# A change to a kernel

A Trainium2 kernel in Tile. Each change is traced through the code before it is run; then its result is given, and at the end why.

## The inputs

From the reference program:

~~~python
D_MODEL = 1024
BATCH = 1
SEQ = 256
DEPTH = 2
N_MIXERS = 2
PLE_DIM = 256
FFN_HIDDEN = ((8 * D_MODEL // 3 + 255) // 256) * 256
DA_HEADS = 8
DA_HEAD_DIM = D_MODEL // (2 * DA_HEADS)
Q_BLOCK = 128
NA_HEADS = 16
NA_HEAD_DIM = D_MODEL // NA_HEADS
GRID_W = 64
NA_KR = 8
NA_KC = 16
NORM_EPS = 1e-6
SUBLN_EPS = 1e-5
N_HEADS = 16
HEAD_DIM = D_MODEL // N_HEADS
HD = N_HEADS * HEAD_DIM
D_FF = ((8 * D_MODEL + 3 * 256 - 1) // (3 * 256)) * 256
BLOCK_Q = 128
N_A = DEPTH // 2
N_B = DEPTH - N_A
EPS = 1e-6
_drawn_inputs = setup_inputs
def setup_inputs(seed=0):
    out = dict(first_inputs(seed))
    for name, value in second_inputs(seed + 1).items():
        if name != "x":
            out[name + "_2"] = value
    return out
def setup_inputs(seed=0):
    import zlib
    import numpy as np
    out = dict(_drawn_inputs(seed))
    spreads = {}
    factors = {'norm_ple': 5.791,
     'da_lambda_k1': 8.0,
     'da_lambda_q2': 8.0,
     'na_b_qkv': 3.836,
     'attn_norm_g_2': 2.789,
     'shared_norm_g_2': 3.397,
     'shared_b_f_2': 5.372,
     'shared_k_norm_g_2': 8.0,
     'fox_q_norm_g_2': 8.0,
     'ple_norm_g_2': 8.0}
    for name, (base, spread) in spreads.items():
        noise = np.random.default_rng([zlib.crc32(name.encode()), seed]).standard_normal(out[name].shape)
        drawn = base * np.exp(spread * noise) if base else spread * noise
        out[name] = __import__('jax').numpy.asarray(drawn.astype(out[name].dtype))
    for name, factor in factors.items():
        out[name] = (out[name] * factor).astype(out[name].dtype)
    return out
~~~

## The kernel

This version passes the check below. Parts that the changes do not touch are left out, as marked.

~~~python
import functools
import math
from contextlib import ExitStack
import concourse.bass as bass
import concourse.tile as tile
from concourse import mybir
from concourse.masks import make_identity
from concourse._compat import with_exitstack
F32 = mybir.dt.float32
F32R = mybir.dt.float32r
AF = mybir.ActivationFunctionType
ALU = mybir.AluOpType
AX = mybir.AxisListType
P = 128
S = 256
D = 1024
# ... lines 17 to 22 stand in the diff
BIG = 3.4e38
NEG = -1e30
LAM_INIT = 0.8 - 0.6 * math.exp(-0.3 * 0)
G_MIX, G_FFN, G_PLE, G_FIN = (0, 8), (16, 24), (32, 40), 48
G_ATT2, G_SH, G_FFN2, G_PLE2 = (56, 64), 72, (80, 88), (96, 104)
# ... lines 28 to 47 stand in the diff
            nc.scalar.activation(hi, src, AF.Identity, bias=bias),
            nc.vector.scalar_tensor_tensor(out=lo, in0=src, scalar=bias, in1=hi.bitcast(F32),
                                           op0=ALU.add, op1=ALU.subtract),
        )
    if scale is not None:
        return (
            nc.scalar.activation(hi, src, AF.Copy, scale=scale),
            nc.vector.scalar_tensor_tensor(out=lo, in0=src, scalar=scale, in1=hi.bitcast(F32),
                                           op0=ALU.mult, op1=ALU.subtract),
        )
    return (
        nc.scalar.activation(hi, src, AF.Copy),
        nc.vector.tensor_tensor(out=lo, in0=src, in1=hi.bitcast(F32), op=ALU.subtract),
    )
class Weights:
# ... lines 63 to 121 stand in the diff
    specs, C = [], {}
    def gain(i, k0):
        if i is None:
            return None
        def g(k):
            t = C["g_l2"] if i == G_L2 else gc[:, i : i + 8]
            return t[:, k0 + k : k0 + k + 1]
        return g
    def add(ap, cols, k0=0, k1=None, g=None):
        k1 = ap.shape[0] if k1 is None else k1
        for k in range(k0, k1, 4 * P):
            e = min(k1, k + 4 * P)
            specs.append(((e - k) // P, cols[1] - cols[0], [ap[k:e, cols[0] : cols[1]]],
                          gain(g, k // P)))
# ... lines 136 to 139 left out
    g512 = lambda i: (i * CG, i * CG + CG)
# ... lines 141 to 151 left out
        for cg in range(2):
            add(down, g512(cg))
        for cg in range(2):
# ... lines 155 to 161 left out
            i = l - 2
            wo = a["sb_w_o_2"][0] if i == 0 else a["fox_w_o_2"][0]
            gu = a["ffn_w_gu_2"][i]
            add_tail(wo, a["ple_w_proj_2"][i], (gu, 0), (gu, F), a["ffn_w_d_2"][i],
                     a["ple_w_gate_2"][i], G_FFN2[i], G_PLE2[i])
    def add256(ap, c, g):
        specs.append((8, 256, [ap[:, c : c + 256]], gain(g, 0)))
    for l in range(4):
# ... lines 170 to 191 stand in the diff
    h = []
    for t in range(2):
        ht = cst.tile([P, D], F32, tag=f"h{t}", name=f"h{t}")
        nc.scalar.dma_start(out=ht, in_=a["x"][0, t * P : (t + 1) * P, :])
        h.append(ht)
    gc = cst.tile([P, NG], F32, tag="gc", name="gc")
    nc.sync.dma_start(out=gc, in_=a["gains"])
    lrow = bp.tile([P, 4, 64], F32, tag="bias", name="lrow")
    nc.scalar.dma_start(out=lrow.rearrange("p a b -> p (a b)"),
                        in_=a["lam"].to_broadcast([P, 256]))
    W = Weights(nc, raw, whp, wlp, specs)
    mhalf = cst.tile([P, 8], F32, tag="mhalf", name="mhalf")
    nc.gpsimd.memset(mhalf, -0.5)
    cnt = [0]
    def nm(s):
        cnt[0] += 1
        return f"{s}_{cnt[0]}"
# ... lines 209 to 211 left out
    def utile(tag, shape, dt=F32):
        return up.tile(shape, dt, tag=tag, name=nm(tag), bufs=U_BUFS[tag])
    def pair(tag, shape):
        return utile(tag, shape, F32R), utile(tag, shape, F32R)
    def bank(tag):
        return psp.tile([P, 512], F32, tag=tag, name=nm("ps_" + tag), bufs=PS_BUFS[tag])
# ... lines 218 to 222 left out
    stile = lambda shape, dt=F32: st.tile(shape, dt, tag="st", name=nm("st"))
    small = lambda tag, n=1: sm.tile([P, 8], F32, tag=tag, name=nm(tag))[:, 0:n]
    split_out = functools.partial(split, nc)
    last_pow, last_mm = [None], [None]
    def power(v, n=1):
        return nc.gpsimd.tensor_tensor(out=v, in0=v, in1=mhalf[:, 0:n], op=ALU.pow)
    def norm_x(between=None):
        res = []
        bk = banks(["sc", "sc", "tr", "o"])
        for t in range(2):
            hi, lo = pair("x", [P, DC, P])
            for c4 in range(0, DC, 4):
# ... lines 235 to 238 left out
                for c in range(c4, c4 + 4, XP):
                    last = split_out(
# ... lines 241 to 243 left out
            if between:
                between(t, last)
        return res
    def rstd_of(t):
        r = rp.tile([P, 2], F32, tag="rs", name=nm("rs"))
        for cg in range(2):
            nc.scalar.activation(junk, h[t][:, cg * CG : (cg + 1) * CG], AF.Square,
                                 accum_out=r[:, cg : cg + 1])
        r0 = r[:, 0:1]
        nc.gpsimd.tensor_tensor(out=r0, in0=r0, in1=r[:, 1:2], op=ALU.add)
        nc.gpsimd.tensor_scalar(r0, r0, 1.0 / D, EPS, op0=ALU.mult, op1=ALU.add)
# ... lines 255 to 267 stand in the diff
        return tuple(y[:, k0 : k0 + n, t * P : (t + 1) * P] for y in x)
    mm3_banks, mm4_banks = banks(["mm"]), banks(["mm", "mm", "mm", "kt"])
    def project(x, n=CG, bk=mm3_banks, by_t=False):
        w = W.take(2)
        res = [next(bk)[:, 0:n] for _ in range(2)]
        order = [(k, t) for k in range(2) for t in range(2)]
# ... lines 274 to 305 stand in the diff
    def constants():
        def const(tag, n, fill):
            c = cst.tile([P, n], F32, tag=tag, name=tag)
            nc.gpsimd.memset(c, fill)
            return c
        def select(ap, n, base, cm, step, fill):
            nc.gpsimd.affine_select(
                out=ap, in_=ap, pattern=[[step, n]], compare_op=ALU.is_ge, fill=fill, base=base,
                channel_multiplier=cm,
            )
        nd = cst.tile([P, 384], F32, tag="nd", name="nd")
# ... lines 317 to 330 left out
        ones = const("ones", P, 1.0)
# ... lines 332 to 342 left out
        sub8 = cst.tile([P, 1], F32, tag="sub8", name="sub8")
# ... lines 344 to 352 left out
        gqk8 = cst.tile([P, 1], F32, tag="gqk8", name="gqk8")
# ... lines 354 to 356 left out
        bfrow = cst.tile([P, NH], F32, tag="bfrow", name="bfrow")
# ... lines 358 to 367 left out
        C.update(ndist=ndist, wmask=wmask, smask=smask, cmask=cmask, ones=ones, tri_le=tri_le, nlam=nlam, sub8=sub8, bq8=bq8, gqk8=gqk8, bfrow=bfrow, rep=rep, g_l2=g_l2)
# ... lines 369 to 371 left out
        b = bp.tile([P, 2, 6, 64], F32, tag="bias", name=nm("nb"))
        for r2 in range(2):
# ... lines 374 to 386 left out
    def evac_each(scale, bias=None):
        def f(r, b, c0):
            for c in range(2):
# ... lines 390 to 392 left out
                else:
                    i = bias[1] + c0 + c
                    nc.scalar.activation(r[:, c], src, AF.Identity, scale=scale,
                                         bias=bias[0][:, i : i + 1])
        return f
    etile = lambda: ep.tile([P, 2, S], F32, tag="e", name=nm("e"))
    attile = lambda: atp.tile([P, 2, S], F32, tag="at", name=nm("at"))
    def scores(q, k):
        bs = [bank("sc"), bank("sc")]
        for t in range(2):
            for j in range(2):
                r0 = 64 * j
# ... lines 405 to 408 left out
    def exp_rows(b, bias, e, mn, ss, scale=-1.0):
        nc.vector.tensor_tensor_reduce(out=e, in0=b, in1=bias, scale=scale, scalar=BIG,
                                       op0=ALU.add, op1=ALU.min, accum_out=mn)
        nc.scalar.activation(e, e, AF.Exp, bias=mn, scale=-1.0, accum_out=ss)
    def diff_chunk(hd, q, k, v, oT):
        slope = 2.0 ** (-(hd + 1))
        bs = scores(q, k)
        es = [etile(), etile()]
        mn, ss, rr, cf = small("mn", 4), small("ss", 4), small("rr", 4), small("cf", 2)
        for t in range(2):
            for m in range(2):
# ... lines 420 to 425 stand in the diff
        nc.vector.scalar_tensor_tensor(out=cf, in0=s2[:, :, 0], scalar=C["nlam"], in1=r2[:, :, 1],
                                       op0=ALU.mult, op1=ALU.mult)
        for t in range(2):
            e = es[t]
            nc.vector.scalar_tensor_tensor(out=e[:, 0], in0=e[:, 1], scalar=cf[:, t : t + 1],
                                           in1=e[:, 0], op0=ALU.mult, op1=ALU.add)
        yield
        bt = bank("tr")
        btv = bt.rearrange("p (k q) -> p k q", k=2)
        for t in range(2):
            for c in range(2):
                nc.tensor.transpose(btv[:, c, t * P : (t + 1) * P],
# ... lines 438 to 462 stand in the diff
        bs = scores(q, k)
        mn, ss, rr = small("mn", 4), small("ss", 4), small("rr", 4)
        es = [etile(), etile()]
        for j in range(2):
            for t in range(2):
                i = 2 * j + t
# ... lines 469 to 474 stand in the diff
                i = 2 * j + t
                nc.vector.tensor_scalar(es[j][:, t], es[j][:, t], rr[:, i : i + 1], None,
                                        op0=ALU.mult)
        yield
        bo = bank("o")
        for j in range(2):
            bt = bank("tr")
            btv = bt.rearrange("p (k q) -> p k q", k=2)
            for t in range(2):
                for c in range(2):
                    nc.tensor.transpose(btv[:, c, t * P : (t + 1) * P],
# ... lines 486 to 498 stand in the diff
            b = bank("sc")
            nc.tensor.matmul(b[:, 0:P], qj[:, 0:P], kj[:, 0:P], start=True, stop=True)
            nc.tensor.matmul(b[:, P:384], qj[:, P:S], kj, start=True, stop=True)
            dg = b.rearrange("p (x c) -> p x c", c=S)[:, :, 0:P]
            nc.vector.tensor_tensor(out=dg, in0=dg,
# ... lines 504 to 511 stand in the diff
                nc.vector.tensor_tensor_scan(out=rev, data0=rev,
# ... lines 513 to 519 stand in the diff
            hd = 2 * hp + j
            r0 = 64 * j
            bt = bank("tr")
            for x in range(3):
# ... lines 524 to 540 stand in the diff
                                 s.rearrange("p h d -> p (h d)"), AF.Square)
            r = small("r", nh)
# ... lines 543 to 572 stand in the diff
        for j in range(2):
            b = bank("sc")
            nc.tensor.matmul(b[:, 0:P], q[0:66, j, 0:P], k[0:66, j, 0:P], start=True, stop=True)
            nc.tensor.matmul(b[:, S : 2 * S], q[0:66, j, P:S], k[0:66, j], start=True, stop=True)
            i = 2 * j
            exp_rows(b[:, 0:P], C["cmask"][:, P:S], es[j][:, 0, 0:P], mn[:, i : i + 1],
# ... lines 579 to 584 stand in the diff
            nc.vector.tensor_scalar(e[:, 0, 0:P], e[:, 0, 0:P], rr[:, 2 * j : 2 * j + 1], None,
                                    op0=ALU.mult)
            nc.vector.tensor_scalar(e[:, 1], e[:, 1], rr[:, 2 * j + 1 : 2 * j + 2], None,
                                    op0=ALU.mult)
        yield
        bo = bank("o")
        for j in range(2):
            hd = 2 * hp + j
            e = es[j]
            bt = bank("tr")
            nc.tensor.transpose(bt[:, 0:P], e[:, 0, 0:P], ident)
            nc.tensor.transpose(bt[:, P:S], e[:, 1, 0:P], ident)
# ... lines 597 to 622 stand in the diff
            ps = bank("mm")[:, 0:NH]
            nc.tensor.matmul(ps, C["tri_le"], ls[t], start=True, stop=t == 0)
            if t == 1:
                nc.tensor.matmul(ps, C["ones"], ls[0], start=False, stop=True)
            f = cst.tile([P, NH], F32, tag=f"fc{t}", name=f"fc{t}")
            nc.vector.tensor_copy(f, ps)
            fc.append(f)
        return fc
    def load_p(p_ap):
        pr = pxp.tile([P, 2, S], F32, tag="pr", name=nm("pr"))
        px = pxp.tile([P, 2, 2, S], F32R, tag="px", name=nm("px"))
        keep = tc.keep_in_program_order
        keep(nc.gpsimd.dma_start(out=pr, in_=p_ap.rearrange("(k p) s -> p k s", p=P)))
        keep(nc.scalar.activation(px[:, 0], pr, AF.Copy))
        keep(nc.vector.tensor_tensor(out=px[:, 1], in0=pr, in1=px[:, 0].bitcast(F32),
                                     op=ALU.subtract))
        return px[:, 0], px[:, 1]
    def ple_proj(x):
        w = W.take(1)[0]
        pj = [utile("pj", [P, D]) for _ in range(2)]
# ... lines 643 to 649 stand in the diff
    def add_h(t, cg, src):
        d = h[t][:, cg * CG : (cg + 1) * CG]
        nc.vector.tensor_tensor(out=d, in0=src, in1=d, op=ALU.add)
    def ffn(x, rs, extra):
        aTs = []
        bk = banks(["tr", "sc", "o", "sc"])
        for grp in range(6):
            aT = pair("a" if grp < 4 else "o", [P, 4, S])
            if grp < 5:
                pg = project(x, bk=mm4_banks, by_t=grp == 0)
                pu = project(x, bk=mm4_banks)
# ... lines 661 to 666 left out
            for t in range(2):
# ... lines 668 to 675 left out
                dst = tuple(y[:, 0 : n // P, t * P : (t + 1) * P] for y in aT)
# ... lines 677 to 679 left out
        for cg in range(2):
            ps = [next(mm4_banks), next(mm4_banks)]
# ... lines 682 to 685 left out
            ws = W.take(3)
            for t in range(2):
# ... lines 688 to 690 left out
                add_h(t, cg, ps[t])
    def ple(pj, last):
        x = norm_x()
        rs = [rstd_of(t) for t in range(2)]
        for cg in range(2):
            for t, ps in enumerate(project(x, bk=mm4_banks, by_t=True)):
                s = stile([P, CG])
                nc.scalar.activation(s, ps, AF.Sigmoid, scale=rs[t])
                nc.vector.tensor_tensor(out=s, in0=s, in1=pj[t][:, cg * CG : (cg + 1) * CG],
                                        op=ALU.mult)
                add_h(t, cg, s)
# ... lines 702 to 707 stand in the diff
            gf = []
            for cg in range(2):
                gt = bp.tile([P, CG], F32, tag="bias", name=nm("gf"))
                nc.gpsimd.dma_start(out=gt, in_=a["norm_final"][:, cg * CG : (cg + 1) * CG]
                                    .to_broadcast([P, CG]))
                gf.append(gt)
            rs = []
            for t in range(2):
                r1 = rstd_of(t)
                for cg in range(2):
                    d = h[t][:, cg * CG : (cg + 1) * CG]
                    nc.vector.scalar_tensor_tensor(out=d, in0=d, scalar=r1, in1=gf[cg],
                                                   op0=ALU.mult, op1=ALU.mult)
                r2 = rstd_of(t)
                nc.gpsimd.tensor_tensor(out=r2, in0=r2, in1=r1, op=ALU.mult)
                rs.append(r2)
        elif l == 3:
            x = norm_x()
            rs = [rstd_of(t) for t in range(2)]
        elif l == 0:
            order = ExitStack()
            def after(ins):
                for i in ins:
                    order.enter_context(tc.issue_after(i.ins))
            def between(t, last):
                after(last)
                if t == 0:
                    W.fetch()
                    after(W.last)
            with order:
                x = norm_x(between)
                rs = [rstd_of(t) for t in range(2)]
# ... lines 740 to 748 stand in the diff
                ek, chunk = evac_copy(1.0), diff_chunk
            elif l == 1:
                eq = evac_each(scale=0.125, bias=(C["bq8"], 0))
                ek = evac_each(scale=1.0, bias=(gc, G_BNA + 8))
                chunk = na_chunk
# ... lines 754 to 826 stand in the diff
        def extra(grp):
            if l == 0 and grp < 4:
                with tc.issue_after(last_pow[0].ins):
                    na_bias_prepare(2 * grp)
                    na_bias_prepare(2 * grp + 1)
        ffn(x, rs, extra)
        ple(pj, l == 3)
# ... lines 834 to 869 left out
~~~

## The check

Each version is built for the chip and then run in the instruction-level simulator with its race detector on. The run must end, and the outputs must be finite and agree with the reference within bounds. A version can fail by a data race, a semaphore race, a deadlock, NaN or inf, wrong values, a read of memory that it has not written, or a refusal by the build. The simulator fills memory that was never written with NaN and refuses most reads of bytes that still belong to an earlier tile. Tile gives a tile its slot at its first write; tiles of one tag take their slots in the order in which the code first writes them, while other ready work may be reordered; a deadlock over slots is found when the kernel is built.

## Change 1, to the kernel above

~~~diff
--- before.py
+++ after.py
@@ -17,6 +17,7 @@
 F = 2816
 DC = D // P
 CG = 512
+LEAD = 8
 NH = 16
 EPS = 1e-6
 SUBLN_EPS = 1e-5
@@ -28,20 +29,24 @@
 G_SUB, G_BNA = 112, 113
 NG = G_BNA + 24
 G_L2 = -1
-class Pipeline:
-    def __init__(self, n):
-        self.n, self.open = n, []
-    def _finish(self):
-        for _ in self.open.pop(0):
-            pass
-    def add(self, gen):
-        next(gen)
-        self.open.append(gen)
-        if len(self.open) == self.n:
-            self._finish()
-    def end(self):
-        while self.open:
-            self._finish()
+class Flow:
+    def __init__(self, W):
+        self.at, self.todo, self.W = 0, [], W
+    def put(self, place, fn):
+        self.todo.append((place, len(self.todo), fn))
+    def later(self, groups, fn):
+        self.put(self.at + groups, fn)
+    def due(self, end=math.inf):
+        while self.todo and min(self.todo)[0] <= end:
+            first = min(self.todo)
+            self.todo.remove(first)
+            first[2]()
+    def run(self, gen):
+        for slots in gen:
+            self.at += 1
+            self.W.used += slots
+            self.W.fill(LEAD)
+            self.due(self.at)
 def split(nc, hi, lo, src, scale=None, bias=None):
     if bias is not None:
         return (
@@ -63,59 +68,68 @@
     def __init__(self, nc, raw, wh, wl, specs):
         self.nc, self.raw, self.wh, self.wl = nc, raw, wh, wl
         self.specs = specs
-        self.ready, self.i, self.n = [], 0, 0
+        self.ready, self.taken = [], 0
+        self.made = self.used = 0
+        self.pieces = self._pieces()
+    def _pieces(self):
+        nc = self.nc
+        for i, (nk, ncol, parts, gain) in enumerate(self.specs):
+            size, w = nk * ncol, min(ncol, CG)
+            t = self.raw.tile([P, 2048], F32, tag="raw", name=f"raw{i}")
+            tv = t[:, 0:size].rearrange("p (k n) -> p k n", k=nk)
+            c0 = 0
+            for ap in parts:
+                n = ap.shape[1]
+                step = nk if i else nk // 4
+                for k in range(0, nk, step):
+                    nc.sync.dma_start(
+                        out=tv[:, k : k + step, c0 : c0 + n],
+                        in_=ap[k * P : (k + step) * P, :].rearrange("(k p) n -> p k n", p=P),
+                    )
+                c0 += n
+            got, first = [], self.made
+            for a in range(0, size, w):
+                c = a % CG if w == 256 else 0
+                if c == 0:
+                    hi = self.wh.tile([P, CG], F32R, tag="wh", name=f"wh{i}_{a}")
+                    lo = self.wl.tile([P, CG], F32R, tag="wl", name=f"wl{i}_{a}")
+                got.append((hi[:, c : c + w], lo[:, c : c + w]))
+                self.last = split(nc, *got[-1], t[:, a : a + w], scale=gain and gain(a // ncol))
+                if c + w > 256:
+                    self.made += 1
+                    if a + w < size:
+                        yield
+            self.ready.append((got, first))
+            yield
+    def fill(self, n):
+        while self.made < self.used + n and next(self.pieces, self) is not self:
+            pass
     def fetch(self):
-        nc = self.nc
-        nk, ncol, parts, gain = self.specs[self.n]
-        i = self.n
-        self.n += 1
-        size = nk * ncol
-        t = self.raw.tile([P, 2048], F32, tag="raw", name=f"raw{i}")
-        hi = self.wh.tile([P, 2048], F32R, tag="wh", name=f"wh{i}")
-        lo = self.wl.tile([P, 2048], F32R, tag="wl", name=f"wl{i}")
-        tv = t[:, 0:size].rearrange("p (k n) -> p k n", k=nk)
-        c0 = 0
-        for ap in parts:
-            w = ap.shape[1]
-            step = nk if i else nk // 4
-            for k in range(0, nk, step):
-                nc.sync.dma_start(
-                    out=tv[:, k : k + step, c0 : c0 + w],
-                    in_=ap[k * P : (k + step) * P, :].rearrange("(k p) n -> p k n", p=P),
-                )
-            c0 += w
-        step = ncol if gain else 512
-        for a in range(0, size, step):
-            b = min(size, a + step)
-            w, h, l = t[:, a:b], hi[:, a:b], lo[:, a:b]
-            g = gain(a // ncol) if gain else None
-            self.last = split(nc, h, l, w, scale=g)
-        self.ready.append(
-            tuple(x[:, 0:size].rearrange("p (k n) -> p k n", k=nk) for x in (hi, lo))
-        )
-    def prefetch(self, n):
-        while self.n < len(self.specs) and self.n < self.i + n:
-            self.fetch()
+        n = len(self.ready)
+        while len(self.ready) == n:
+            next(self.pieces)
     def take(self, n=1):
-        self.prefetch(n)
-        got = self.ready[self.i : self.i + n]
-        self.ready[self.i : self.i + n] = [None] * n
-        self.i += n
-        return got
+        while len(self.ready) < self.taken + n:
+            next(self.pieces)
+        got = self.ready[self.taken : self.taken + n]
+        self.ready[self.taken : self.taken + n] = [None] * n
+        self.taken += n
+        self.used = max(self.used, got[0][1])
+        return [y[0] for y in got]
 @with_exitstack
 def two_blocks_kernel(ctx: ExitStack, tc: tile.TileContext, a: dict, out: bass.AP):
     nc = tc.nc
     PS = bass.MemoryType.PSUM
     pool = lambda name, bufs, **kw: ctx.enter_context(tc.tile_pool(name=name, bufs=bufs, **kw))
     cst = pool("cst", 1)
-    raw, whp, wlp = pool("raw", 3), pool("wh", 3), pool("wl", 3)
+    raw, whp, wlp = pool("raw", 2), pool("wh", 12), pool("wl", 12)
     up = pool("u", 4)
     pxp = pool("px", 1)
     st = pool("st", 5)
-    ep = pool("e", 4)
-    atp = pool("at", 2)
-    bp = pool("bias", 2)
-    sm = pool("sm", 3)
+    ep = pool("e", 6)
+    atp = pool("at", 4)
+    bp = pool("bias", 4)
+    sm = pool("sm", 6)
     rp = pool("rp", 4)
     drp = pool("drp", 1, space=bass.MemoryType.DRAM)
     psp = pool("psp", 1, space=PS)
@@ -170,22 +184,23 @@
         if l < 3:
             w = (a["da_w_qkv"], a["na_w_qkv"], a["sb_w_qkv_2"])[l][0]
             gm = (G_MIX[0], G_MIX[1], G_L2)[l]
-            for g in (0, 2, 4, 5):
+            for g in (0, 2, 4):
                 add(w, g512(g), g=gm)
             for c in (512, 768):
                 add256(w, c, gm)
                 add256(w, D + c, gm)
+            add(w, g512(5), g=gm)
         else:
             w, wq = a["shared_w_kvf_2"], a["fox_w_q_2"][0]
             gq = G_ATT2[1]
             add(w, g512(0), g=G_SH)
             add(w, (D + 768, 2 * D + NH), g=G_SH)
+            add(wq, g512(0), g=gq)
             add(w, g512(2), g=G_SH)
-            add(wq, g512(0), g=gq)
-            add256(w, D + 512, G_SH)
             for c in (512, 768):
                 add256(w, c, G_SH)
                 add256(wq, c, gq)
+            add256(w, D + 512, G_SH)
         tail_specs(l)
     ident = cst.tile([P, P], F32, tag="ident", name="ident")
     make_identity(nc, ident)
@@ -255,13 +270,11 @@
         last_pow[0] = power(r0)
         return r0
     def mm3(ps, x, w, first, last):
-        n = w[0].shape[1]
-        for k in range(n):
+        for k, (wh, wl) in enumerate(w):
             xh, xl = x[0][:, k], x[1][:, k]
-            nc.tensor.matmul(ps, xh, w[1][:, k], start=first and k == 0, stop=False)
-            nc.tensor.matmul(ps, xh, w[0][:, k], start=False, stop=False)
-            last_mm[0] = nc.tensor.matmul(ps, xl, w[0][:, k], start=False,
-                                          stop=last and k == n - 1)
+            nc.tensor.matmul(ps, xh, wl, start=first and k == 0, stop=False)
+            nc.tensor.matmul(ps, xh, wh, start=False, stop=False)
+            last_mm[0] = nc.tensor.matmul(ps, xl, wh, start=False, stop=last and k == len(w) - 1)
     def chunks(x, k0, n, t=None):
         if t is None:
             return tuple(y[:, k0 : k0 + n] for y in x)
@@ -274,32 +287,43 @@
         for k, t in sorted(order, key=lambda y: y[::-1]) if by_t else order:
             mm3(res[t], chunks(x[t], 4 * k, 4), w[k], k == 0, k == 1)
         return res
-    def project256(x):
-        w = W.take(1)[0]
-        res = []
-        for t in range(2):
-            ps = bank("mm")[:, 0:256]
-            mm3(ps, x[t], w, True, True)
-            res.append(ps)
-        return res
-    def project_n(x, n, by_t=False):
-        return project(x, by_t=by_t) if n == 4 else project256(x)
+    def groups(x, n, done, by_t=False, nk=2):
+        w = W.take(1 if n == 256 else 2)
+        nk = 2 if n == CG else 4
+        res = [bank("mm")[:, 0:n] for _ in range(2)]
+        order = [(k, t) for k in range(0, DC, 8 // len(w)) for t in range(2)]
+        if by_t or len(w) == 1:
+            order.sort(key=lambda y: y[::-1])
+        for k0, t in order:
+            wk = w[k0 // 4 if len(w) == 2 else 0]
+            for k in range(0, 8 // len(w), nk):
+                mm3(res[t], chunks(x[t], k0 + k, nk), wk[k : k + nk],
+                    k0 + k == 0, k0 + k + nk == DC)
+                if k0 + k + nk == DC:
+                    done(t, res[t])
+                yield 2 if n > 256 and n < CG else 1
     def keep_v(x, rs, v, c0, n=CG):
-        for t, ps in enumerate(project(x) if n == CG else project256(x)):
+        def done(t, ps):
             nc.scalar.activation(v[t][:, c0 : c0 + n], ps, AF.Copy, scale=rs[t])
-    def keep_t(x, rs, r, c0, n, evac, by_t=False):
+        return groups(x, n, done)
+    def keep_t(flow, x, rs, r, c0, n, evac, by_t=False):
         stg = []
-        for t, ps in enumerate(project_n(x, n, by_t)):
-            s = stile([P, CG])
-            nc.scalar.activation(s[:, 0 : n * P], ps, AF.Copy, scale=rs[t])
-            stg.append(s)
-        for c2 in range(0, n, 2):
+        def turn(c2):
             b = bank("kt")
             for c in range(2):
                 for t in range(2):
                     nc.tensor.transpose(b[:, (2 * c + t) * P : (2 * c + t + 1) * P],
                                         stg[t][:, (c2 + c) * P : (c2 + c + 1) * P], ident)
             evac(r[:, c2 : c2 + 2], b, c0 + c2)
+        def done(t, ps):
+            s = stile([P, CG])
+            nc.scalar.activation(s[:, 0 : n * P], ps, AF.Copy, scale=rs[t])
+            stg.append(s)
+            if t == 1:
+                for c2 in range(0, n, 2):
+                    flow.later(TURN + c2, functools.partial(turn, c2))
+        return groups(x, n * P, done, by_t)
+    TURN = 2
     AH = 2
     RC = 31
     junk = cst.tile([P, CG], F32, tag="junk", name="junk")
@@ -420,6 +444,7 @@
                 i = 2 * t + m
                 exp_rows(bs[m][:, t * S : (t + 1) * S], C["ndist"][t], es[t][:, m], mn[:, i : i + 1],
                          ss[:, i : i + 1], scale=-slope)
+        yield
         nc.vector.reciprocal(rr, ss)
         r2 = rr.rearrange("p (t m) -> p t m", m=2)
         s2 = ss.rearrange("p (t m) -> p t m", m=2)
@@ -438,25 +463,31 @@
                                     es[t][:, 0, c * P : (c + 1) * P], ident)
         aT = attile()
         nc.scalar.activation(aT.rearrange("p k q -> p (k q)"), bt, AF.Copy)
+        yield
         bo = bank("o")
+        on = st.tile([P, 2, P], F32, tag="on", name=nm("on"), bufs=2)
         f = small("f", 2)
         for t in range(2):
             o = bo[:, t * P : (t + 1) * P]
             for c in range(2):
                 nc.tensor.matmul(o, aT[:, c, t * P : (t + 1) * P], v[c][:, hd * P : (hd + 1) * P],
                                  start=c == 0, stop=c == 1)
-            nc.scalar.activation(junk[:, 0:P], o, AF.Square, scale=rr[:, 2 * t : 2 * t + 1],
-                                 accum_out=f[:, t : t + 1])
-        r0 = r2[:, :, 0]
+        for t in range(2):
+            nc.scalar.activation(on[:, t], bo[:, t * P : (t + 1) * P], AF.Copy,
+                                 scale=rr[:, 2 * t : 2 * t + 1])
+            nc.vector.tensor_tensor_reduce(out=junk[:, 0:P], in0=on[:, t], in1=on[:, t], scale=1.0,
+                                           scalar=0.0, op0=ALU.mult, op1=ALU.add,
+                                           accum_out=f[:, t : t + 1])
         nc.gpsimd.tensor_scalar(f, f, 1.0 / P, SUBLN_EPS, op0=ALU.mult, op1=ALU.add)
         power(f, 2)
-        nc.gpsimd.tensor_tensor(out=f, in0=f, in1=r0, op=ALU.mult)
-        on = st.tile([P, 2, P], F32, tag="on", name=nm("on"), bufs=2)
-        nc.vector.tensor_tensor(out=on, in0=bo[:, 0:S].rearrange("p (t d) -> p t d", t=2),
-                                in1=f.unsqueeze(2).to_broadcast([P, 2, P]), op=ALU.mult)
-        for t in range(2):
-            nc.tensor.transpose(bo[:, S + t * P : S + (t + 1) * P], on[:, t], ident)
-        split_out(oT[0], oT[1], bo[:, S : 2 * S], scale=C["sub8"])
+        yield
+        nc.vector.tensor_tensor(out=on, in0=on, in1=f.unsqueeze(2).to_broadcast([P, 2, P]),
+                                op=ALU.mult)
+        yield
+        bt = bank("tr")
+        for t in range(2):
+            nc.tensor.transpose(bt[:, t * P : (t + 1) * P], on[:, t], ident)
+        split_out(oT[0], oT[1], bt[:, 0:S], scale=C["sub8"])
     def na_chunk(hp, q, k, v, oT):
         bias = bp.tile([P, 2, 384], F32, tag="bias", name=nm("nb"))
         nc.gpsimd.dma_start(out=bias.rearrange("p j e -> p (j e)"), in_=nb_dram[hp])
@@ -469,6 +500,7 @@
                 o0 = (2 - 2 * t) * 64
                 exp_rows(bs[j][:, t * S : (t + 1) * S], bias[:, j, o0 : o0 + S], es[j][:, t],
                          mn[:, i : i + 1], ss[:, i : i + 1])
+        yield
         nc.vector.reciprocal(rr, ss)
         for j in range(2):
             for t in range(2):
@@ -486,13 +518,14 @@
                                         es[j][:, t, c * P : (c + 1) * P], ident)
             aT = attile()
             nc.scalar.activation(aT.rearrange("p k q -> p (k q)"), bt, AF.Copy)
+            yield
             hd = 2 * hp + j
             for c in range(2):
                 nc.tensor.matmul(bo[64 * j : 64 * j + 64, 0:S], v[c][:, hd * 64 : (hd + 1) * 64],
                                  aT[:, c], start=c == 0, stop=c == 1)
         split_out(oT[0], oT[1], bo[:, 0:S], bias=gc[:, G_BNA + 16 + hp : G_BNA + 17 + hp])
     def stick_chunk(hp, q, k, v, oT):
-        ws = []
+        ws, cs, bs = [], [], []
         for j in range(2):
             r0 = 64 * j
             qj, kj = q[r0 : r0 + 64], k[r0 : r0 + 64]
@@ -504,8 +537,12 @@
                                     in1=C["smask"].unsqueeze(1).to_broadcast([P, 2, P]), op=ALU.add)
             w = etile().rearrange("p a b -> p (a b)")[:, 0:384]
             c = etile().rearrange("p a b -> p (a b)")[:, 0:384]
+            nc.scalar.activation(c, b[:, 0:384], AF.Sigmoid, scale=-1.0)
             nc.scalar.activation(w, b[:, 0:384], AF.Sigmoid)
-            nc.scalar.activation(c, b[:, 0:384], AF.Sigmoid, scale=-1.0)
+            ws.append(w)
+            cs.append(c)
+        yield
+        for w, c in zip(ws, cs):
             for x0, n in ((0, P), (P, S)):
                 rev = bass.AP(tensor=c.tensor, offset=c.offset + x0 + n - 1,
                               ap=[list(c.ap[0]), [-1, n]])
@@ -513,7 +550,6 @@
                                              data1=C["ones"][:, 0:1].to_broadcast([P, n]),
                                              initial=1.0, op0=ALU.mult, op1=ALU.min)
             nc.vector.tensor_tensor(out=w[:, 0:383], in0=w[:, 0:383], in1=c[:, 1:384], op=ALU.mult)
-            ws.append(w)
         yield
         bo = bank("o")
         for j in range(2):
@@ -524,17 +560,44 @@
                 nc.tensor.transpose(bt[:, x * P : (x + 1) * P], ws[j][:, x * P : (x + 1) * P], ident)
             av = attile().rearrange("p k q -> p (k q)")[:, 0:384]
             nc.scalar.activation(av, bt[:, 0:384], AF.Copy)
+            yield
             o = bo[r0 : r0 + 64]
             nc.tensor.matmul(o[:, 0:S], v[0][:, hd * 64 : (hd + 1) * 64], av[:, 0:S],
                              start=True, stop=False)
             nc.tensor.matmul(o[:, P:S], v[1][:, hd * 64 : (hd + 1) * 64], av[:, S:384],
                              start=False, stop=True)
         split_out(oT[0], oT[1], bo[:, 0:S])
-    def fox_keep(pss, rs, fc, c0, n, is_q):
-        res = [utile("a", [P, 4, S]) for _ in range(n // 2)]
+    def fox_keep(flow, x, rs, fc, res, c0, n, is_q, turn_after, by_t=False):
         nh, h0 = 2 * n, 2 * c0
         gas = []
-        for t, ps in enumerate(pss):
+        def turn(h2):
+            g = slice(h2, h2 + 4)
+            for t in range(2):
+                f = fc[t][:, h0 + h2 : h0 + h2 + 4].unsqueeze(2)
+                one = C["ones"][:, 0:4].unsqueeze(2)
+                if is_q:
+                    nc.gpsimd.tensor_copy(gas[t][:, g, 64:65], f)
+                    nc.gpsimd.tensor_copy(gas[t][:, g, 65:66], one)
+                else:
+                    nc.gpsimd.tensor_copy(gas[t][:, g, 64:65], one)
+                    nc.gpsimd.tensor_scalar(gas[t][:, g, 65:66], f, -1.0, None, op0=ALU.mult)
+            for h in (h2, h2 + 2):
+                b = bank("kt")
+                for j in range(2):
+                    for t in range(2):
+                        nc.tensor.transpose(b[0:66, (2 * j + t) * P : (2 * j + t + 1) * P],
+                                            gas[t][:, h + j], ident)
+                dst = res[h // 4][0:66, h % 4 : h % 4 + 2].rearrange("p h s -> p (h s)")
+                if is_q:
+                    nc.scalar.activation(dst, b[0:66], AF.Copy, scale=C["gqk8"][0:66])
+                else:
+                    nc.vector.tensor_copy(dst, b[0:66])
+        def normed(s, r):
+            ga = bp.tile([P, 8, 66], F32, tag="bias", name=nm("ga"))[:, 0:nh]
+            nc.vector.tensor_tensor(out=ga[:, :, 0:64], in0=s,
+                                    in1=r.unsqueeze(2).to_broadcast([P, nh, 64]), op=ALU.mult)
+            gas.append(ga)
+        def done(t, ps):
             s, sq = stile([P, 8, 64])[:, 0:nh], stile([P, 8, 64])[:, 0:nh]
             nc.scalar.activation(s.rearrange("p h d -> p (h d)"), ps, AF.Copy, scale=rs[t])
             nc.scalar.activation(sq.rearrange("p h d -> p (h d)"),
@@ -543,30 +606,11 @@
             nc.vector.tensor_reduce(out=r, in_=sq, axis=AX.X, op=ALU.add)
             nc.gpsimd.tensor_scalar(r, r, 1.0 / 64, EPS, op0=ALU.mult, op1=ALU.add)
             power(r, nh)
-            ga = bp.tile([P, 8, 66], F32, tag="bias", name=nm("ga"))[:, 0:nh]
-            nc.vector.tensor_tensor(out=ga[:, :, 0:64], in0=s,
-                                    in1=r.unsqueeze(2).to_broadcast([P, nh, 64]), op=ALU.mult)
-            f = fc[t][:, h0 : h0 + nh].unsqueeze(2)
-            one = C["ones"][:, 0:nh].unsqueeze(2)
-            if is_q:
-                nc.gpsimd.tensor_copy(ga[:, :, 64:65], f)
-                nc.gpsimd.tensor_copy(ga[:, :, 65:66], one)
-            else:
-                nc.gpsimd.tensor_copy(ga[:, :, 64:65], one)
-                nc.gpsimd.tensor_scalar(ga[:, :, 65:66], f, -1.0, None, op0=ALU.mult)
-            gas.append(ga)
-        for h2 in range(0, nh, 2):
-            b = bank("kt")
-            for j in range(2):
-                for t in range(2):
-                    nc.tensor.transpose(b[0:66, (2 * j + t) * P : (2 * j + t + 1) * P],
-                                        gas[t][:, h2 + j], ident)
-            dst = res[h2 // 4][0:66, h2 % 4 : h2 % 4 + 2].rearrange("p h s -> p (h s)")
-            if is_q:
-                nc.scalar.activation(dst, b[0:66], AF.Copy, scale=C["gqk8"][0:66])
-            else:
-                nc.vector.tensor_copy(dst, b[0:66])
-        return res
+            flow.later(2, lambda: normed(s, r))
+            if t == 1:
+                for h2 in range(0, nh, 4):
+                    flow.later(turn_after + h2 // 2, functools.partial(turn, h2))
+        return groups(x, n * P, done, by_t)
     def fox_chunk(hp, q, k, v, oT):
         es = [etile(), etile()]
         mn, ss, rr = small("mn", 4), small("ss", 4), small("rr", 4)
@@ -579,6 +623,7 @@
                      ss[:, i : i + 1])
             exp_rows(b[:, S : 2 * S], C["cmask"], es[j][:, 1], mn[:, i + 1 : i + 2],
                      ss[:, i + 1 : i + 2])
+        yield
         nc.vector.reciprocal(rr, ss)
         for j in range(2):
             e = es[j]
@@ -597,26 +642,24 @@
             nc.tensor.transpose(bt[:, S:384], e[:, 1, P:S], ident)
             av = attile().rearrange("p k q -> p (k q)")[:, 0:384]
             nc.scalar.activation(av, bt[:, 0:384], AF.Copy)
+            yield
             o = bo[64 * j : 64 * j + 64]
             nc.tensor.matmul(o[:, 0:S], v[0][:, hd * 64 : (hd + 1) * 64], av[:, 0:S],
                              start=True, stop=False)
             nc.tensor.matmul(o[:, P:S], v[1][:, hd * 64 : (hd + 1) * 64], av[:, S:384],
                              start=False, stop=True)
         split_out(oT[0], oT[1], bo[:, 0:S])
-    def log_sigmoid(pss, rs):
-        ls = []
-        for t, ps in enumerate(pss):
-            f = cst.tile([P, NH], F32, tag=f"f{t}", name=f"f{t}")
-            nc.vector.scalar_tensor_tensor(out=f, in0=ps, scalar=rs[t], in1=C["bfrow"], op0=ALU.mult,
-                                           op1=ALU.add)
-            l = cst.tile([P, NH], F32, tag=f"l{t}", name=f"l{t}")
-            nc.scalar.activation(l, f, AF.Abs)
-            nc.scalar.activation(l, l, AF.Exp, scale=-1.0)
-            nc.scalar.activation(l, l, AF.Ln, bias=1.0)
-            nc.vector.scalar_tensor_tensor(out=l, in0=f, scalar=0.0, in1=l, op0=ALU.min,
-                                           op1=ALU.subtract)
-            ls.append(l)
-        return ls
+    def log_sigmoid(t, ps, rs):
+        f = cst.tile([P, NH], F32, tag=f"f{t}", name=f"f{t}")
+        nc.vector.scalar_tensor_tensor(out=f, in0=ps, scalar=rs[t], in1=C["bfrow"], op0=ALU.mult,
+                                       op1=ALU.add)
+        l = cst.tile([P, NH], F32, tag=f"l{t}", name=f"l{t}")
+        nc.scalar.activation(l, f, AF.Abs)
+        nc.scalar.activation(l, l, AF.Exp, scale=-1.0)
+        nc.scalar.activation(l, l, AF.Ln, bias=1.0)
+        nc.vector.scalar_tensor_tensor(out=l, in0=f, scalar=0.0, in1=l, op0=ALU.min,
+                                       op1=ALU.subtract)
+        return l
     def cumsum(ls):
         fc = []
         for t in range(2):
@@ -643,7 +686,7 @@
         for t in range(2):
             for cg in range(2):
                 ps = next(mm4_banks)
-                mm3(ps, chunks(x, 0, 2, t), tuple(y[:, :, cg * CG : (cg + 1) * CG] for y in w),
+                mm3(ps, chunks(x, 0, 2, t), w[cg::2],
                     True, True)
                 nc.scalar.activation(pj[t][:, cg * CG : (cg + 1) * CG], ps, AF.Copy)
         return pj
@@ -702,6 +745,12 @@
                 if last:
                     nc.sync.dma_start(out=out[0, t * P : (t + 1) * P, cg * CG : (cg + 1) * CG],
                                       in_=h[t][:, cg * CG : (cg + 1) * CG])
+    PLACES = [
+        [(s, s + 2, s + 4, s + 6, s + 8, s + 9) for s in (20, 24.2, 28.4, 32.6, 36.8, 41, 45.2, 49.4)],
+        [(s, s + 2, s + 4, s + 6, s + 8) for s in (20, 24.2, 28.4, 32.6, 36.8, 41, 45.2, 49.4)],
+        [(s, s + 2, s + 4, s + 6, s + 8) for s in (20, 24.2, 28.4, 32.6, 36.8, 41, 45.2, 49.4)],
+        [(s, s + 2, s + 4, s + 6, s + 8) for s in (26, 29.6, 33.2, 36.8, 41.5, 45, 49.5, 52)],
+    ]
     for l in range(4):
         if l == 2:
             x = norm_x()
@@ -740,9 +789,28 @@
         else:
             x = norm_x()
             rs = [rstd_of(t) for t in range(2)]
-        o2 = lambda: pair("o", [P, 4, S])
-        cut = lambda y, c: tuple(z[:, c] for z in y)
+        oTs = [pair("o", [P, 4, S]) for _ in range(2)]
+        cut = lambda c: tuple(z[:, c % 4] for z in oTs[c // 4])
         p_ap = a["pT"][l] if l < 2 else a["pT_2"][l - 2]
+        flow = Flow(W)
+        v = [utile("a", [P, D]) for _ in range(2)]
+        b4 = []
+        def wo_first():
+            b4.extend(next(mm4_banks) for _ in range(4))
+            for cg in range(2):
+                w = W.take(1)[0]
+                for t in range(2):
+                    for k in (0, 2):
+                        mm3(b4[2 * cg + t], chunks(oTs[0], k, 2, t),
+                            w[k : k + 2], k == 0, False)
+                        yield 1
+            ws.extend(W.take(2))
+            for cg in range(2):
+                for t in range(2):
+                    mm3(b4[2 * cg + t], chunks(oTs[1], 0, 2, t),
+                        ws[cg][0:2], False, False)
+                    yield 0
+        ws = []
         if l < 3:
             if l == 0:
                 eq = evac_each(scale=lambda c: 0.125 * 2.0 ** (c + 1))
@@ -754,73 +822,56 @@
             else:
                 eq, ek, chunk = evac_copy(0.125), evac_copy(1.0), stick_chunk
             q, k = utile("a", [P, 4, S]), utile("a", [P, 4, S])
-            keep_t(x, rs, q, 0, 4, eq, True)
-            keep_t(x, rs, k, 0, 4, ek)
-            if l == 0:
+            qk = [utile("a", [P, 4, S]) for _ in range(2)]
+            qs = [q[:, c] for c in range(4)] + [y[:, c] for y in qk for c in range(2)]
+            ks = [k[:, c] for c in range(4)] + [y[:, 2 + c] for y in qk for c in range(2)]
+            work = [keep_t(flow, x, rs, q, 0, 4, eq, True), keep_t(flow, x, rs, k, 0, 4, ek),
+                    keep_v(x, rs, v, 0)]
+            for c0 in (4, 6):
+                y = qk[c0 // 2 - 2]
+                work += [keep_t(flow, x, rs, y[:, 0:2], c0, 2, eq),
+                         keep_t(flow, x, rs, y[:, 2:4], c0, 2, ek)]
+            work += [keep_v(x, rs, v, CG), wo_first()]
+            places = PLACES[l]
+        else:
+            chunk = fox_chunk
+            tc.keep_in_program_order(
+                nc.scalar.preload_act_table_set("natural_log_exp_and_others"))
+            ls, fc = [], []
+            def values_gates(t, ps):
+                nc.scalar.activation(v[t][:, 768:1024], ps[:, 0:256], AF.Copy, scale=rs[t])
+                ls.append(log_sigmoid(t, ps[:, 256 : 256 + NH], rs))
+                if t == 1:
+                    flow.later(5, lambda: fc.extend(cumsum(ls)))
+            q, k = ([utile("a", [P, 4, S]) for _ in range(2)] for _ in range(2))
+            qs, ks = ([y[c // 2][:, 2 * (c % 2) : 2 * (c % 2) + 2] for c in range(4)] for y in (q, k))
+            keep = lambda *y: fox_keep(flow, x, rs, fc, *y)
+            work = [keep(k, 0, 4, False, 10, True), groups(x, 256 + NH, values_gates),
+                    keep(q, 0, 4, True, 4), keep_v(x, rs, v, 0)]
+            for c0 in (4, 6):
+                y = [[utile("a", [P, 4, S])] for _ in range(2)]
+                for z, u in zip((ks, qs), y):
+                    z += [u[0][:, 0:2], u[0][:, 2:4]]
+                work += [keep(y[0], c0, 2, False, 4), keep(y[1], c0, 2, True, 4)]
+            work += [keep_v(x, rs, v, CG, 256), wo_first()]
+            places = PLACES[l]
+        for c in range(8):
+            gen = chunk(c, qs[c], ks[c], v, cut(c))
+            for n in places[c]:
+                flow.put(n, functools.partial(next, gen, None))
+        px = []
+        flow.put(24, lambda: px.extend(load_p(p_ap)))
+        for i, y in enumerate(work):
+            flow.run(y)
+            if l == 0 and i == 1:
                 with tc.issue_after(last_pow[0].ins):
                     constants()
-            v = [utile("a", [P, D]) for _ in range(2)]
-            W.prefetch(AH)
-            oTs = [o2(), o2()]
-            run = Pipeline(2)
-            for c in range(4):
-                run.add(chunk(c, q[:, c], k[:, c], v, cut(oTs[0], c)))
-                if c == 0:
-                    keep_v(x, rs, v, 0)
-            keep_v(x, rs, v, CG)
-            px = load_p(p_ap)
-            for c0 in (4, 6):
-                qk = utile("a", [P, 4, S])
-                keep_t(x, rs, qk[:, 0:2], c0, 2, eq)
-                keep_t(x, rs, qk[:, 2:4], c0, 2, ek)
-                W.prefetch(AH)
-                for c in range(2):
-                    run.add(chunk(c0 + c, qk[:, c], qk[:, 2 + c], v, cut(oTs[1], c0 - 4 + c)))
-            run.end()
-        else:
-            tc.keep_in_program_order(
-                nc.scalar.preload_act_table_set("natural_log_exp_and_others"))
-            kp = project(x, by_t=True)
-            v = [utile("a", [P, D]) for _ in range(2)]
-            fp = project(x, 256 + NH)
-            for t in range(2):
-                nc.scalar.activation(v[t][:, 768:1024], fp[t][:, 0:256], AF.Copy, scale=rs[t])
-            ls = log_sigmoid([y[:, 256 : 256 + NH] for y in fp], rs)
-            keep_v(x, rs, v, 0)
-            with tc.issue_after(last_mm[0].ins):
-                fc = cumsum(ls)
-            k = fox_keep(kp, rs, fc, 0, 4, False)
-            q = fox_keep(project(x), rs, fc, 0, 4, True)
-            keep_v(x, rs, v, CG, 256)
-            px = load_p(p_ap)
-            oTs = [o2(), o2()]
-            run = Pipeline(2)
-            W.prefetch(AH)
-            two = lambda y, c: y[c // 2][:, 2 * (c % 2) : 2 * (c % 2) + 2]
-            for c in range(4):
-                run.add(fox_chunk(c, two(q, c), two(k, c), v, cut(oTs[0], c)))
-            for c0 in (4, 6):
-                k = fox_keep(project256(x), rs, fc, c0, 2, False)
-                q = fox_keep(project256(x), rs, fc, c0, 2, True)
-                W.prefetch(AH)
-                for c in range(2):
-                    run.add(fox_chunk(c0 + c, two(q, c), two(k, c), v, cut(oTs[1], c0 - 4 + c)))
-            run.end()
-        b4 = [next(mm4_banks) for _ in range(4)]
-        acc = [[b4[0], b4[2]], [b4[1], b4[3]]]
-        for cg in range(2):
-            w = W.take(1)[0]
-            for t in range(2):
-                mm3(acc[t][cg], chunks(oTs[0], 0, 4, t), w, True, False)
-        ws = W.take(2)
-        part = lambda w, c: tuple(y[:, c : c + 2] for y in w)
-        for cg in range(2):
-            for t in range(2):
-                mm3(acc[t][cg], chunks(oTs[1], 0, 2, t), part(ws[cg], 0), False, False)
+        flow.due()
         for t in range(2):
             for cg in range(2):
-                mm3(acc[t][cg], chunks(oTs[1], 2, 2, t), part(ws[cg], 2), False, True)
-                add_h(t, cg, acc[t][cg])
+                ps = b4[2 * cg + t]
+                mm3(ps, chunks(oTs[1], 2, 2, t), ws[cg][2:4], False, True)
+                add_h(t, cg, ps)
         x = norm_x()
         rs = [rstd_of(t) for t in range(2)]
         pj = ple_proj(px)
~~~

### Trace

1. The diff, in order.
- `LEAD = 8` and class `Flow` replace `Pipeline`: a counter `at`, a list of `(place, index, fn)`, one step per yield.
- `Weights`: 2048-wide `wh`/`wl` tiles become 512-wide pieces, counted by `made` and `used`; `take` returns lists of (hi, lo).
- Pools: raw 3 to 2, wh/wl 3 to 12 (smaller tiles), e 4 to 6, at 2 to 4, bias 2 to 4, sm 3 to 6.
- Specs: `g512(5)` moves behind the 256-wide pieces; in layer 3 the q piece and `D + 512` move.
- `mm3`: adapted to the new lists; `groups`, `keep_v`, `keep_t`: generators, with turns through bank `kt` delayed by `flow.later`.
- Chunks gain yields; `diff_chunk` reads `bo` into `on` and transposes into a `tr` bank.
- `fox_keep`, `log_sigmoid`, `ple_proj`: adapted to the new lists and delays.
- `PLACES`, `wo_first` and the main loop: chunk segments run at fixed values of `at`.

2. Weights: do slots and counts agree? A 512-wide spec of 4 chunks makes 4 slots; `groups` takes 2 specs and yields 8 times with 1. A 256-wide spec has size 2048, two pieces per slot, 4 slots, and yields 4 times. The 272-wide group makes 8 slots and yields 4 times with 2. With `by_t`, t=0 passes all 8 slots in 4 yields, so `used` = first+4 and `fill(8)` makes pieces up to first+11. That is 12 live, which fits `pool("wh", 12)`. The next yield has read chunks 0 and 1 for t=1, so piece first+12 has a released slot. This closes by the count 12.

3. Specs against takes. Layers 0 to 2: g0, g2, g4, then the q/k 256 pairs at 512 and 768, then g5. `work` is q, k, v low, q4, k4, q6, k6, v high: the same order. Layer 3: k, gates, q, v low, k4, q4, k6, q6, then `D + 512`; the work matches. In `ple_proj`, pieces of a 2 by 1024 spec lie as k0c0, k0c1, k1c0, k1c1, and `w[cg::2]` picks k0 and k1 of one half. Closed.

4. Trips of `groups` in layer 0. For n=512, `order` has four entries, (0,0), (0,1), (4,0), (4,1), with two inner trips each: 8 yields. For n=256, two entries and two inner trips: 4 yields. `at` therefore spans q 0–8, k 8–16, v low 16–24, q4 24–28, k4 28–32, q6 32–36, k6 36–40, v high 40–48, `wo_first` 48–60.
`done` runs before the yield that completes a t. For v low, t=0 completes at the sixth trip (at=21) and t=1 at the eighth (at=23). For v high the values are 45 and 47.

5. Are q and k turned before the chunks score them? q finishes at 7 and turns at 9 and 11; k finishes at 15 and turns at 17 and 19. Chunk 0 starts at 20. q4 turns at 29, k4 at 33, q6 at 37, k6 at 41; chunk 4 starts at 36.8 and chunk 6 at 45.2. All turns precede their readers and also precede `wo_first`, whose four banks from `mm4_banks` include `kt`. Closed.

6. Is v written before the chunks read it? `diff_chunk` splits as: scores and exponentials; reciprocals and combination; transposes to `aT`; then, after the new third yield,
`nc.tensor.matmul(o, aT[:, c, t * P : (t + 1) * P], v[c][:, hd * P : (hd + 1) * P],`
in segment 4. `PLACES[0]` gives six places per chunk, matching five yields. Segment 4 is at s+6.
Chunk 0: 26, columns 0–127, written at 21 and 23. Chunk 3: s=32.6, so 38.6, columns 384–511, also written by then.
Chunk 4: s=36.8, segment 4 at 42.8. `self.due(self.at)` fires it when `at` reaches 43. With hd=4 it reads `v[0][:, 512:640]` and `v[1][:, 512:640]`.

7. Who writes columns 512–639 before that? Only `keep_v(x, rs, v, CG)`, whose `done` does `nc.scalar.activation(v[t][:, c0 : c0 + n], ps, AF.Copy, scale=rs[t])`. Step 4 puts it at 45 for t=0 and 47 for t=1, both traced after the read at 43. `v` is a new pair, `v = [utile("a", [P, D]) for _ in range(2)]`, every layer, so an older layer's half is not a legitimate source.
Could scheduling put the later write first? The read is traced first, so the write is a write after a read and is held behind it. No `put` or `later` moves `keep_v`. The low-half write has already given the tile its slot, so the read addresses real bytes that this tile has not written: never-written memory, or bytes of an earlier `a` tile. This follows through to a failure.

8. Other layers. Chunk 5 of layer 0 (s=41) reads at 47, after v[0] at 45 but before v[1], whose `done` is called after `due(47)`. Layers 1 and 2 use the same starts, and their first v read is also segment 4: chunk 4 at 42.8, heads 8 and 9, columns 512 up. They have the same fault. Layer 3 puts chunk 4 at 41.5, so its v read is at 47.5, run at 48. Its 256-wide v finishes at 45 and 47, and columns 768–1023 come from `values_gates` at 10 and 11. Layer 3 is in order.

9. Gates in layer 3: `cumsum` is put at 11+5=16. The first turn that reads `fc` is at 7+10=17. q turns at 23 and 25, chunk 0 starts at 26. Closed by 16 before 17.

10. `min(self.todo)` compares functions if place and index tie, and `len(self.todo)` can repeat after removals. Layer 3 has coinciding places. At 19 the k turn has index 43 and the q `normed` has 42. At 35, 39 and 43 the two indices differ by 2 or 3. At 45 and 47 the new entries have 20 and 21, against 25 and 26 for chunk 5. Layer 0 at 41 has 24 against 30. No tie appears.

11. Slots in the chunks. `stick_chunk` holds four e tiles from its first segment; c tiles end at s+2 and w tiles by s+6, while the next chunk starts at s+4.2, so at most 6 are live, equal to `pool("e", 6)`. A fox `bo` is first written at s+6 and last read at s+8; the next chunk's first write is at least 2.5 later than this chunk's first write (52 after 49.5). `PS_BUFS` and `U_BUFS` are left out, so the complete space and slot totals cannot be formed.

12. The premature v read is met on every schedule, first in layer 0, chunk 4. The build's slot search is not shown to fail by any printed line. The simulator refuses bytes left from an earlier tile, and bytes never written are NaN, so the forecast is a read of unwritten memory, with NaN downstream the nearest alternative.

Verdict before the run: it reads memory that it has not written, or goes out of bounds (chance of passing: 4 in 100).

### Result

The version read memory that it had not written, or went out of bounds.

~~~text
RuntimeError: Attempt to read data for sbuf tensor a_15_182 (id: 32) accessed memory that's uninitialized
~~~

## Trying a fix

Steps 6 and 7 found this: `a_15_182` carries tag `a`, likely one of `v`; no printed line fixes id 32. Chunk 4's segment 4 must run after 47. Moving `PLACES` suffices.

~~~diff
--- before.py
+++ after.py
@@ -747,7 +747,7 @@
                                       in_=h[t][:, cg * CG : (cg + 1) * CG])
     PLACES = [
-        [(s, s + 2, s + 4, s + 6, s + 8, s + 9) for s in (20, 24.2, 28.4, 32.6, 36.8, 41, 45.2, 49.4)],
-        [(s, s + 2, s + 4, s + 6, s + 8) for s in (20, 24.2, 28.4, 32.6, 36.8, 41, 45.2, 49.4)],
-        [(s, s + 2, s + 4, s + 6, s + 8) for s in (20, 24.2, 28.4, 32.6, 36.8, 41, 45.2, 49.4)],
+        [(s, s + 2, s + 4, s + 6, s + 8, s + 9) for s in (20, 24.2, 28.4, 32.6, 41.2, 45.4, 49.6, 53.8)],
+        [(s, s + 2, s + 4, s + 6, s + 8) for s in (20, 24.2, 28.4, 32.6, 41.2, 45.4, 49.6, 53.8)],
+        [(s, s + 2, s + 4, s + 6, s + 8) for s in (20, 24.2, 28.4, 32.6, 41.2, 45.4, 49.6, 53.8)],
         [(s, s + 2, s + 4, s + 6, s + 8) for s in (26, 29.6, 33.2, 36.8, 41.5, 45, 49.5, 52)],
     ]
~~~

Chunk 4 now reads `v` at 47.2, run at 48, after both writes, in layers 0 to 2. Chunk 5 ends at 54.4 at the latest, before `wo_first` reads its output at 56; `flow.due()` finishes chunk 7. Spacing stays at least 4.2, so live tiles do not increase. The remaining risk is a hidden slot deadlock in banks or tag `a`, whose counts are left out, or another fault in layer 3. Chance of passing: 82 in 100.

The patched version passed the check.

The run passed and bears out that later places for chunks 4 to 7 suffice. It was not made on a chip, and no printed count shows how much slot room was left in the banks or in tag `a`. The patch cures the fault in all three rows. It gives up overlap: in layers 0 to 2 chunk 7's last places, 61.8 and in layer 0 also 62.8, lie past 60 and are left to `flow.due()`. No other place needs mending.

## Why change 1 failed

Deciding rule, from Tile's tracking of a write after a read: a write traced later stays behind the earlier read, so a read traced too early is never filled in by scheduling. A chip would therefore probably compute with whatever bytes lie there (inferred, not run).

Before the change, layers 0 to 2 traced `keep_v(x, rs, v, CG)` before any chunk from 4 on was added.

The trace in hindsight. The forecast was right. Steps 6, 7 and 8 decided it, and recounted, all hold. Step 8's second case, chunk 5 reading at 47 before the `v[1]` write, is real in the failing version; in the patched version that read has place 51.4 and runs at 52. Its finding that layer 3 is in order also recounts: writes at 45 and 47, read at 48. The result settles step 7's either-or: the bytes were reported as uninitialized, not as an earlier tile's. Step 11 left slot totals open because `PS_BUFS` and `U_BUFS` are left out; the patched version passed the build with its new places.

To carry over. When consumers are moved from program order to fixed places on a counter, recount for each consumer the place of its first read of every operand against the place of the write that fills those exact columns, not just the tile's first write.
